# A change to a kernel

A Trainium2 kernel in Tile. Each change is traced through the code before it is run; then its result is given, and at the end why.

## The inputs

From the reference program:

~~~python
D_MODEL = 1024
BATCH = 1
SEQ = 1024
DEPTH = 1
HEAD_DIM = 64
A_GROUPS = 12
A_WIDTH = A_GROUPS * HEAD_DIM
A_CHUNK = 128
B_BLOCKS = 12
B_WIDTH = 768
B_BLOCK_DIM = B_WIDTH // B_BLOCKS
B_CONV = 4
RG_C = 8.0
C_HEADS = 12
C_WIDTH = C_HEADS * HEAD_DIM
C_CONFIGS = ((128, 1), (512, 4), (2048, 16))
ATT_BLOCK = 128
N_BUCKETS = 32
MAX_DISTANCE = 2048
N_BRANCH = 3
D_FF = 2816
FFN_CONV = 3
EPS = 1e-6
NEG_INF = -1e30
IN_COLS = 2 * A_WIDTH + 2 * B_WIDTH + 3 * C_WIDTH + N_BRANCH * D_MODEL
kernel_name = "hybrid_gated_parallel_mixers"
_first_inputs = setup_inputs
~~~

The reference program's inputs, by name, type and shape:

~~~text
x: float32 [1, 1024, 1024]
c: float32 [1, 1024]
w_ada: float32 [1, 1024, 6144]
b_ada: float32 [1, 6144]
norm1: float32 [1, 1024]
w_in: float32 [1, 1024, 8448]
a_ln: float32 [1, 768]
a_ws: float32 [1, 12, 128, 128]
a_bs: float32 [1, 12, 128]
b_conv_w: float32 [1, 4, 768]
b_conv_b: float32 [1, 768]
b_wa: float32 [1, 12, 64, 64]
b_ba: float32 [1, 768]
b_wx: float32 [1, 12, 64, 64]
b_bx: float32 [1, 768]
b_lam: float32 [1, 768]
rel_table: float32 [32, 12]
p_a: float32 [1, 768, 1024]
p_b: float32 [1, 768, 1024]
p_c: float32 [1, 768, 1024]
w_out: float32 [1, 1024, 1024]
norm2: float32 [1, 1024]
f_wgate: float32 [1, 1024, 2816]
f_wup: float32 [1, 1024, 2816]
f_conv_w: float32 [1, 3, 2816]
f_conv_b: float32 [1, 2816]
f_wdown: float32 [1, 2816, 1024]
final_norm: float32 [1024]
~~~

## The kernel

This version passes the check below. Parts that the changes do not touch are left out, as marked.

~~~python
import math
from contextlib import ExitStack
import numpy as np
import concourse.bass as bass
import concourse.tile as tile
from concourse import mybir
from concourse._compat import with_exitstack
from concourse.masks import make_identity
F32 = mybir.dt.float32
F32R = mybir.dt.float32r
BF16 = mybir.dt.bfloat16
AF = mybir.ActivationFunctionType
OP = mybir.AluOpType
PSUM = bass.MemoryType.PSUM
DRAM = bass.MemoryType.DRAM
P = 128
S = 1024
D = 1024
KD = D // P
NT = S // P
HALF = 512
W = 768
KW = W // P
NH = 12
# ... lines 25 to 27 left out
EPS = 1e-6
COL = dict(au=0, av=768, bx=1536, bg=2304, cq=3072, ck=3840, cv=4608, z=5376)
RW = 384
CSPLIT = 4
# ... lines 32 to 41 left out
def shape_constants():
# ... lines 43 to 46 left out
    add = np.zeros((2, RW), np.float32)
    for cfg, (ok, dil) in enumerate(((near, 1), (near | hop, 4))):
        bucket = _t5_bucket(np.maximum(delta, 0) * dil)
        onehot[bucket[ok], cfg, np.arange(RW)[ok]] = 1.0
        add[cfg] = np.where(ok, 0.0, BIG)
    add[1] += np.where(near & hop, -math.log(2.0), 0.0).astype(np.float32)
    return {"k_onehot": onehot, "k_add": np.ascontiguousarray(np.broadcast_to(add[None], (P, 2, RW)))}
def bcast_rows(ap, parts, n):
    return bass.AP(tensor=ap.tensor, offset=ap.offset, ap=[[0, parts], [1, n]])
@with_exitstack
def trunk(ctx: ExitStack, tc: tile.TileContext, I: dict, out: bass.AP, dbg=None):
    nc = tc.nc
    pe, act, dve, pool = nc.tensor, nc.scalar, nc.vector, nc.gpsimd
    for n in ("w_ada", "b_ada", "norm1", "w_in", "a_ln", "a_ws", "a_bs", "b_conv_w", "b_conv_b", "b_wa", "b_ba",
              "b_wx", "b_bx", "b_lam", "p_a", "p_b", "p_c", "w_out", "norm2", "f_wgate", "f_wup", "f_conv_w",
              "f_conv_b", "f_wdown", "x"):
        I[n] = I[n][0]
    x = I["x"]
    const = ctx.enter_context(tc.tile_pool(name="const", bufs=1))
    dram = ctx.enter_context(tc.tile_pool(name="dram", bufs=1, space=DRAM))
    ring = ctx.enter_context(tc.tile_pool(name="ring", bufs=1))
# ... lines 68 to 78 left out
    z_scr = {n: rows_scr(n, KW) for n in ("au", "bx", "bg")}
    qk_scr = {n: [dram.tile(sh, F32, name=f"{n}{h}_scr") for h in range(NH)]
              for n, sh in (("q", [2, 2, HD, S]), ("k", [2, HD, S]))}
    g_scr = rows_scr("g", 3 * KD)
    o_scr = {b: rows_scr(f"o{b}", KW) for b in "abc"}
    x2_scr = rows_scr("x2", NT)
    ff_scr = rows_scr("ff", KF)
    def rstd_of(ms, eps_, pl):
        t = pl.tile([P, 1], F32, name="rstd", tag="rstd", bufs=4)
        pool.tensor_scalar(t, ms, eps_, None, op0=OP.add)
        pool.tensor_tensor(t, t, mhalf[:, :1], op=OP.pow)
        return t
    def split_to(h, l, src, l_eng, h_eng=None):
        if h_eng is dve:
            dve.tensor_copy(h, src)
        else:
            act.activation(h, src, AF.Copy)
        l_eng.tensor_tensor(l, src, h.bitcast(F32), op=OP.subtract)
    def kview(w, c0, n, r0=0, r1=None):
        return w[r0:r1, c0:c0 + n].rearrange("(k p) c -> p k c", p=P)
    def raw_tile(view, shape):
        raw = ring.tile([P] + shape, F32, tag="raw", bufs=4, name="raw")
        nc.sync.dma_start(raw, view)
        return raw
    def ring_split(src, shape, l_eng):
        h = ring.tile([P] + shape, F32R, tag="wh", bufs=8, name="wh")
        l = ring.tile([P] + shape, F32R, tag="wl", bufs=8, name="wl")
        split_to(h, l, src, l_eng)
        return h, l
# ... lines 108 to 154 stand in the diff
            j = 0
            for k in range(4):
                th, tl = tcomb[tn][k]
                for a, b in ((wh, th), (wh, tl), (wl, th)):
# ... lines 159 to 165 stand in the diff
            pass
    def unit_ts(gb, tcomb, views, ot):
        raws = [raw_tile(v, [4, 256]) for v in views]
# ... lines 169 to 176 stand in the diff
                    banks[t2][bk] = gb()
                if outs[t2] is None:
                    outs[t2] = ot()
                for i in range(2):
                    t = 2 * t2 + i
                    sl = slice(t * P, t * P + P)
                    j = 0
                    for k in range(4):
                        th, tl = tcomb[tn][k]
                        wh, wl = wc[k // 2]
                        for a, b in ((th, wh), (th, wl), (tl, wh)):
                            pe.matmul(banks[t2][bk][:, 256 * i:256 * i + 256], a[:, sl], b[:, k % 2, :],
# ... lines 189 to 195 stand in the diff
    def gb1(bk=None):
        return pp.tile([P, HALF], F32, tag="g", bufs=6, name="g")
    def mb1():
# ... lines 199 to 227 stand in the diff
        pool.memset(rows, 0.0)
        r0 = 0
        for n_, ap in parts:
            nc.gpsimd.dma_start(rows[r0:r0 + ap.shape[0]], ap)
            at[n_] = r0
            r0 += ap.shape[0]
        return rows
    def vec(n_):
        return I[n_].rearrange("(k p) -> k p", p=P)
    def taps(n_):
        return I[n_].rearrange("j (k p) -> (j k) p", p=P)
    rows0 = row_block([("b_ada", vec("b_ada")), ("norm1", vec("norm1")), ("norm2", vec("norm2")),
                       ("b_conv_w", taps("b_conv_w")), ("b_conv_b", vec("b_conv_b")), ("b_ba", vec("b_ba")),
                       ("b_bx", vec("b_bx")), ("b_lam", vec("b_lam"))], "rows0")
    rows1 = row_block([("f_conv_w", taps("f_conv_w")), ("f_conv_b", vec("f_conv_b")), ("a_bs", I["a_bs"])], "rows1")
    act.activation(crow, crow, AF.Silu)
    pt = mb1()
    pe.transpose(pt[:, :8], crow, ident[:8, :8])
    cond = const.tile([P, 8], F32, name="cond")
    dve.tensor_copy(cond, pt[:, :8])
    cols = []
    for rows in (rows0, rows1):
        pt = mb1()
        pe.transpose(pt[:, :P], rows, ident)
        col = const.tile([P, P], F32, name=f"cols{len(cols)}")
        dve.tensor_copy(col, pt[:, :P])
        cols.append(col)
# ... lines 255 to 258 left out
    def ada_part(pl, third, q):
        acc = pl.tile([P, 256], F32, tag="adaa", bufs=1, name="adaa")
        col = third * D + 256 * q
        for kh in range(2):
            wt = raw_tile(kview(I["w_ada"], col, 256, 512 * kh, 512 * kh + 512), [4, 256])
            for i in range(4):
                k = 4 * kh + i
                if k == 0:
                    dve.tensor_scalar(acc, wt[:, i], cond[:, k:k + 1], None, op0=OP.mult)
                else:
                    dve.scalar_tensor_tensor(acc, wt[:, i], cond[:, k:k + 1], acc, op0=OP.mult, op1=OP.add)
        return acc
    def ada_cols(pl, dst, third, q):
        acc = ada_part(pl, third, q)
        pt = mb1()
        for j in range(2):
            pe.matmul(pt[:, j:j + 1], acc[:, j * P:(j + 1) * P], ones[:, 0:1], start=True, stop=True)
        dve.tensor_tensor(dst[:, 2 * q:2 * q + 2], pt[:, 0:2], c0("b_ada", 8 * third + 2 * q, 2), op=OP.add)
    def rms(xt, pl, junk):
        ms = pl.tile([P, 1], F32, tag="ms", bufs=4, name="ms")
        act.activation(junk, xt, AF.Square, scale=1.0 / math.sqrt(D), accum_out=ms)
        return rstd_of(ms, EPS, pl)
    mod1 = const.tile([P, 2, 8], F32, name="mod1")
    mod2 = const.tile([P, 2, 8], F32, name="mod2")
    def scale_cols(mod, norm, q):
# ... lines 284 to 301 stand in the diff
        for k in range(1, KD):
            dve.scalar_tensor_tensor(acc, early[third, q, k], cond[:, k:k + 1], acc, op0=OP.mult, op1=OP.add)
        pt = mb1()
# ... lines 305 to 318 stand in the diff
            for i in range(4):
# ... lines 320 to 357 stand in the diff
                    post(m, j + i)
                    continue
                if post:
                    post(m)
                nc.scalar.dma_start(dst[j + i], m.rearrange("p a b -> p (a b)"))
            if between:
                between.pop(0)()
    def func(f, scale=1.0):
        return lambda m: act.activation(m, m, f, scale=scale)
    def project_rows(j):
        cc = [512 * j, 512 * j + 256]
        dsts = [(v_scr, COL["cv"], c, None) if c < W else (av_scr, COL["av"], c - W, AF.Gelu_apprx_tanh) for c in cc]
        views = [kview(I["w_in"], col + c, 256, 512 * kh, 512 * kh + 512)
                 for (_, col, c, _) in dsts for kh in range(2)]
        outs = unit_ts(gb1, tcomb, views, ot2)
        for t2 in range(2):
            for m, (dst, _, c, f) in zip(outs[t2], dsts):
                if f:
                    act.activation(m, m, f)
                for h in range(2):
                    r0 = h * HALF + 2 * t2 * P
                    nc.scalar.dma_start(dst[r0:r0 + 2 * P, c:c + 256].rearrange("(a p) c -> p a c", p=P),
                                        m[:, h].rearrange("p (a c) -> p a c", a=2))
    def bias_tables(pl):
        onehot = pl.tile([NB, 2, RW], F32, name="onehot")
        nc.gpsimd.dma_start(onehot, I["k_onehot"])
        rel = pl.tile([NB, NH], F32, name="rel")
        nc.gpsimd.dma_start(rel, I["rel_table"])
        relx = pl.tile([NB, NH, NB], F32, name="relx")
        dve.tensor_scalar(relx, rel[:, :, None].to_broadcast([NB, NH, NB]), -1.0, None, op0=OP.mult)
        for cfg in range(2):
            addt = pl.tile([P, RW], F32, tag="addt", bufs=2, name="addt")
            nc.gpsimd.dma_start(addt, I["k_add"][:, cfg, :])
            for g in range(3):
# ... lines 392 to 394 left out
                t = pl.tile([P, RW], F32, tag="btab", bufs=2, name="btab")
                dve.tensor_tensor(t, pt[:, :RW], addt, op=OP.add)
                nc.scalar.dma_start(b_scr[cfg * NH + 4 * g:cfg * NH + 4 * g + 4, :]
                                    .rearrange("h (i u) -> (h i) u", u=RW), t)
    def recurrence_consts(rg):
        lam = c0("b_lam", 0, KW)
        sp = rg.tile([P, KW], F32, name="sp")
# ... lines 402 to 405 left out
        dve.tensor_scalar(sp, zz, 0.0, None, op0=OP.max)
        dve.tensor_tensor(zz, zz, lam, op=OP.min)
        act.activation(zz, zz, AF.Exp)
        dve.tensor_scalar(w2, zz, 2.0, None, op0=OP.add)
# ... lines 410 to 412 left out
        dve.tensor_scalar(zz, w2, 2.0 / 19, 2.0 / 17, op0=OP.mult, op1=OP.add)
        for j in range(15, 0, -2):
            dve.tensor_tensor(zz, zz, w2, op=OP.mult)
            dve.tensor_scalar(zz, zz, 2.0 / j, None, op0=OP.add)
        dve.tensor_tensor(zz, zz, w_, op=OP.mult)
        dve.tensor_tensor(sp, sp, zz, op=OP.add)
        spp = rg.tile([P, KW], F32, name="spp")
        spn = rg.tile([P, KW], F32, name="spn")
        dve.tensor_scalar(spp, sp, 8.0, None, op0=OP.mult)
        dve.tensor_scalar(spn, sp, -8.0, None, op0=OP.mult)
        return spp, spn
    def recurrence(rg, ct, spp, spn):
# ... lines 425 to 429 left out
        nc.sync.dma_start(xp[:, 3:], z_scr["bx"][ct])
        bd = rg.tile([P, 2, P], F32, tag="bd", bufs=1, name="bd")
        pool.memset(bd, 0.0)
        for g, wn in enumerate(("b_wa", "b_wx")):
            for b in range(2):
                nc.sync.dma_start(bd[64 * b:64 * b + 64, g, 64 * b:64 * b + 64], I[wn][2 * ct + b])
        xv = rt("xv", "xv")[:, :S]
        dve.tensor_scalar(xv, xp[:, 3:], c0("b_conv_w", 3 * KW + ct), c0("b_conv_b", ct), op0=OP.mult, op1=OP.add)
        for j in range(3):
            dve.scalar_tensor_tensor(xv, xp[:, j:j + S], c0("b_conv_w", j * KW + ct), xv, op0=OP.mult, op1=OP.add)
        rr = rt("rr", "rr")[:, :S]
        ii = rt("ii", "ii")[:, :S]
        for g, (dst, bn) in enumerate(((rr, "b_ba"), (ii, "b_bx"))):
            for h in range(2):
                pt = mb1()
                pe.matmul(pt, bd[:, g, :], xv[:, HALF * h:HALF * h + HALF], start=True, stop=True)
                act.activation(dst[:, HALF * h:HALF * h + HALF], pt, AF.Sigmoid, bias=c0(bn, ct))
        aa = rt("xp", "aa")[:, :S]
        th = rt("th", "th")[:, :S]
        act.activation(aa, rr, AF.Exp, scale=spn[:, ct:ct + 1])
        act.activation(th, rr, AF.Tanh, scale=spp[:, ct:ct + 1])
        dve.tensor_tensor(rr, aa, aa, op=OP.mult)
        dve.scalar_tensor_tensor(th, rr, 1.0, th, op0=OP.add, op1=OP.mult)
# ... lines 453 to 457 left out
        dve.tensor_tensor_scan(hs, aa, xv, 0.0, op0=OP.mult, op1=OP.add)
        gg = rt("rr", "gg")[:, :S]
        nc.sync.dma_start(gg, z_scr["bg"][ct])
        dve.tensor_tensor(gg, gg, hs, op=OP.mult)
        nc.sync.dma_start(o_scr["b"][ct], gg)
    def spatial_gating(sg):
        stats = sg.tile([P, NT, 2], F32, name="stats")
        for t in range(NT):
            row = sg.tile([P, D], F32, tag="vs", bufs=1, name="row")[:, :W]
# ... lines 467 to 472 left out
            rs = rstd_of(mv[:, 1:2], EPS, sg)
            pool.tensor_copy(stats[:, t, 0:1], mv[:, 0:1])
            pool.tensor_copy(stats[:, t, 1:2], rs)
# ... lines 476 to 479 left out
        for ct in range(KW):
            rows = slice(ct * P, ct * P + P)
            wr = sg.tile([P, 2, P], F32, tag="wr", bufs=1, name="wr")
            nc.sync.dma_start(wr, I["a_ws"][2 * ct:2 * ct + 2].rearrange("g t s -> t g s"))
# ... lines 484 to 490 left out
            nc.sync.dma_start(lnb, bcast_rows(I["a_ln"][rows], P, P))
            vs = sg.tile([P, NT, P], F32, tag="vs", bufs=1, name="vs")
            nc.sync.dma_start(vs, av_scr[:, rows].rearrange("(t p) c -> p t c", p=P))
            for t in range(NT):
                dve.tensor_scalar(vs[:, t, :], vs[:, t, :], stats[:, t, 0:1], stats[:, t, 1:2], op0=OP.subtract,
                                  op1=OP.mult)
            dve.tensor_tensor(vs, vs, lnb[:, None, :].to_broadcast([P, NT, P]), op=OP.mult)
            uu = sg.tile([P, S], F32, tag="uu", bufs=1, name="uu")
            nc.sync.dma_start(uu, z_scr["au"][ct])
            sv = sg.tile([P, NT, P], F32, tag="sv", bufs=1, name="sv")
            for i in range(2):
                pt = mb1()
                pe.matmul(pt, wst[:, i, :], vs[:, :, HD * i:HD * i + HD], start=True, stop=True)
                act.activation(sv[:, :, HD * i:HD * i + HD], pt.rearrange("p (n c) -> p n c", c=HD), AF.Identity,
                               bias=c1("a_bs", 2 * ct + i))
            for h in range(2):
                pt = mb1()
                for n in range(4):
                    pe.transpose(pt[:, n * P:(n + 1) * P], sv[:, 4 * h + n, :], ident)
                sl = slice(HALF * h, HALF * h + HALF)
                dve.tensor_tensor(uu[:, sl], uu[:, sl], pt, op=OP.mult)
            nc.sync.dma_start(o_scr["a"][ct], uu)
    g_rows = {2: dram.tile([1, D], F32, name="g1_scr"), 5: dram.tile([1, D], F32, name="g2_scr")}
    def ada_row(pl, third, q, bank):
        row = pl.tile([1, 256], F32, tag="grow", bufs=1, name="grow")
        c = third * D + q * 256
        nc.sync.dma_start(row, I["b_ada"][c:c + 256].rearrange("(o n) -> o n", o=1))
        acc = ada_part(pl, third, q)
        pt = bank()
        pe.matmul(pt[0:1, :256], ones[:, 0:1], acc, start=True, stop=True)
        dve.tensor_tensor(row, row, pt[0:1, :256], op=OP.add)
# ... lines 522 to 528 stand in the diff
        recurrence(rg, 0, spp, spn)
        for j in range(3):
            project_rows(j)
            recurrence(rg, 1 + j, spp, spn)
        project(COL["au"], z_scr["au"], func(AF.Gelu_apprx_tanh))
        recurrence(rg, 4, spp, spn)
        recurrence(rg, 5, spp, spn)
    with tc.tile_pool(name="sg", bufs=1) as sg, tc.tile_pool(name="hl", bufs=1) as hlp:
        def store_heads(name, ix, j, t):
            for i in range(2):
                nc.scalar.dma_start(qk_scr[name][2 * j + i][ix], t[HD * i:HD * i + HD, :])
        def parts(m, scale, eng):
            mf = m.rearrange("p a b -> p (a b)")
            h = hlp.tile([P, S], F32R, tag="hl", bufs=2, name="hl")
            act.activation(h, mf, AF.Copy, scale=scale)
            h = h.bitcast(F32)
            if scale == 1.0:
                eng.tensor_tensor(mf.bitcast(F32R), mf, h, op=OP.subtract)
            else:
                eng.scalar_tensor_tensor(mf.bitcast(F32R), mf, scale, h, op0=OP.mult, op1=OP.subtract)
            return h, mf
        def post_q(m, j):
            for c, src in enumerate(parts(m, -0.125, dve)):
                store_heads("q", (1, c), j, src)
                dst = hlp.tile([P, S], F32, tag="hl", bufs=2, name="hlp")
                act.activation(dst.rearrange("p (t r i) -> p t r i", t=NT, r=4),
                               src.rearrange("p (t i r) -> p t r i", t=NT, r=4), AF.Copy)
                store_heads("q", (0, c), j, dst)
        def post_k(m, j):
            for c, src in enumerate(parts(m, 1.0, pool)):
                store_heads("k", (c,), j, src)
        project(COL["z"], g_scr, func(AF.Sigmoid), j1=4)
        spatial_gating(sg)
        project(COL["cq"], None, post_q)
        project(COL["ck"], None, post_k)
    hd_s = ctx.enter_context(ExitStack())
    hd = hd_s.enter_context(tc.tile_pool(name="hd", bufs=1))
    with tc.tile_pool(name="ad", bufs=1) as ad:
        def late(a):
            third, q = (4, 3, 2)[a // 4], a % 4
            if third == 2:
                ada_row(ad, 2, q, mb1)
            else:
                ada_cols(ad, mod2[:, 4 - third, :], third, q)
        project(COL["z"], g_scr, func(AF.Sigmoid), [lambda a=a: (late(a), late(a + 1)) for a in range(0, 12, 2)], 4, 16)
        for q in range(2):
            scale_cols(mod2, "norm2", q)
    def load_head(h):
        def tl():
            return hd.tile([P, 2, S], F32R, tag="qk", bufs=2, name="qk") if h % 2 == 0 else \
                wk.tile([P, 2, S], F32R, tag="ot", bufs=2, name="qk")
        qq, kk = tl(), tl()
        nc.gpsimd.dma_start(qq, qk_scr["q"][h].rearrange("a c b s -> (c b) a s"))
        for i in range(2):
            nc.gpsimd.dma_start(kk[HD * i:HD * i + HD], qk_scr["k"][h].rearrange("c b s -> b c s"))
        qp, qn, kh, kl = qq[:, 0], qq[:, 1], kk[:, 0], kk[:, 1]
        bt = hd.tile([P, 2, 256], F32, tag="bt", bufs=2, name="bt")
        for cfg in range(2):
            row = b_scr[cfg * NH + h:cfg * NH + h + 1, :]
            for q in range(4):
                if cfg == 0:
                    src = bass.AP(tensor=row.tensor, offset=row.offset + 127 - q, ap=[[RW - 4, 32], [1, 256]])
                else:
                    src = bass.AP(tensor=row.tensor, offset=row.offset + 127 - 32 * q, ap=[[RW - 1, 32], [1, 256]])
                nc.sync.dma_start(bt[32 * q:32 * q + 32, cfg, :], src)
        return qp, qn, kh, kl, bt
    project(COL["z"], g_scr, func(AF.Sigmoid), (), 16, 20)
    head0 = load_head(0)
    project(COL["z"], g_scr, func(AF.Sigmoid), (), 20, 3 * KD)
    x1.close()
    ps1.close()
    ps2 = ctx.enter_context(ExitStack())
    pq = ps2.enter_context(tc.tile_pool(name="ps2", bufs=1, space=PSUM))
    ps2a = ctx.enter_context(ExitStack())
    pqa = ps2a.enter_context(tc.tile_pool(name="ps2a", bufs=1, space=PSUM, side="right"))
    def gbank(name="g"):
        return pq.tile([P, HALF], F32, tag="g", bufs=2, name=name)
    def tbank(name="t"):
        return pq.tile([P, HALF], F32, tag="t", bufs=2, name=name)
    def sbank(name="s"):
        return pqa.tile([P, HALF], F32, tag="s", bufs=2, name=name)
    def obank(name="o"):
        return pqa.tile([P, HALF], F32, tag="o", bufs=2, name=name)
    mp_s = ctx.enter_context(ExitStack())
    mrg = [mp_s.enter_context(tc.tile_pool(name=f"mrg{h}", bufs=1, side="right")) for h in range(2)]
    mp = mp_s.enter_context(tc.tile_pool(name="mp", bufs=1, side="right"))
    merged = [mp.tile([P, S], F32, tag="m", bufs=8, name="m") for _ in range(KD)]
    def oT(h):
        return mrg[h].tile([P, HALF], F32R, tag="oT", bufs=2 * KW, name="oT")
    def load_branch(b, h, ks):
        res = {}
        for k in ks:
            hh, ll = oT(h), oT(h)
            raw = ll.bitcast(F32)
            nc.sync.dma_start(raw, o_scr[b][k][:, HALF * h:HALF * h + HALF])
# ... lines 624 to 626 left out
    MORDER = [(0, 0), (1, 0), (0, 1), (1, 1)] + [(c, h) for c in range(2, 6) for h in range(2)] \
        + [(6, 0), (7, 0), (6, 1), (7, 1)]
    def merge(b, zi, emit, xs, then=None, k0=0, k1=KW, chunk=6):
# ... lines 630 to 632 left out
        def load(co):
            gate = raw_tile(g_scr[zi * KD + co], [S])
# ... lines 635 to 638 left out
        order = [(0, 0), (0, 1), (1, 0), (1, 1)] * (b == "a") + MORDER[4 * (b == "a"):]
        for at_, (co, h) in enumerate(order):
# ... lines 641 to 643 left out
            gate, ws = loaded[co]
# ... lines 645 to 647 left out
            for k in range(n):
                wh, wl = ws[k // g]
                xh, xl = xs[k0 + k, h]
# ... lines 651 to 662 left out
        dve.tensor_tensor(gate, pt, gate, op=OP.mult)
        pool.tensor_tensor(merged[co][:, sl], merged[co][:, sl], gate, op=OP.add)
    def load_values(ap, hp):
        rows = slice(P * hp, P * hp + P)
        v1 = ap.tile([P, NT, P], F32, tag="v1", bufs=2, name="v1")
# ... lines 668 to 674 left out
    def head_steps(ap, h, pairs):
# ... lines 676 to 684 left out
        def logits(s_):
# ... lines 686 to 705 left out
            for cfg, idx, of, n in todo:
                dve.tensor_tensor_reduce(out=pm[:, of:of + n], in0=sb[:, of:of + n], in1=bt[:, cfg, 256 - n:],
                                         scale=1.0, scalar=3e38, op0=OP.add, op1=OP.min,
                                         accum_out=stt[:, cfg, 0, idx:idx + 1])
                act.activation(pm[:, of:of + n], pm[:, of:of + n], AF.Exp, scale=-1.0,
                               bias=stt[:, cfg, 0, idx:idx + 1], accum_out=stt[:, cfg, 1, idx:idx + 1])
# ... lines 712 to 781 left out
        for s_ in range(7):
            yield h + DQ * s_, lambda s_=s_: logits(s_)
        yield h + DQ * 6 + 0.02, factors
        for s_ in range(7):
# ... lines 786 to 799 left out
    with tc.tile_pool(name="att", bufs=1) as ap, tc.manual_schedule(engines={mybir.EngineType.PE}):
        pairs, xlast = {}, {}
        fill = filler()
        steps = [(t, 1, f) for h in range(NH) for t, f in head_steps(ap, h, pairs)]
# ... lines 804 to 806 left out
        for _, _, f in sorted(steps, key=lambda x_: x_[:2]):
            f()
        for _ in fill:
# ... lines 810 to 819 left out
        raw = raw_tile(kview(I["p_c"], 256 * q, 256, CSPLIT * P, W), [KW - CSPLIT, 256])
        pc.append(ring_split(raw, [KW - CSPLIT, 256], (dve, pool)[q % 2]))
    for h in range(2):
        for co in range(KD):
            nc.sync.dma_start(mhl[co][h][1].bitcast(F32), g_scr[2 * KD + co][:, HALF * h:HALF * h + HALF])
    for h in range(2):
        for co in range(KD):
            sl = slice(HALF * h, HALF * h + HALF)
# ... lines 828 to 830 left out
            for k in range(KW - CSPLIT):
                wh, wl = pc[co // 2]
                xh, xl = xlast[CSPLIT + k, h]
                for a_, b_ in ((wh, xh), (wh, xl), (wl, xh)):
# ... lines 835 to 837 left out
            tmp = ring_tmp([HALF])
            dve.tensor_tensor(tmp, pt, ml.bitcast(F32), op=OP.mult)
            dve.tensor_tensor(tmp, merged[co][:, sl], tmp, op=OP.add)
            split_to(mh, ml, tmp, pool)
    mp_s.close()
    xc2p = x2s.enter_context(tc.tile_pool(name="xc2", bufs=1, side="right"))
    xc2 = {n: xc2m for n in mtag}
    xc2.update({n: xc2p for n in ("B11", "B21", "T1")})
    with tc.tile_pool(name="xh", bufs=1, side="right") as xh_:
        gl_s = ctx.enter_context(ExitStack())
        gl = gl_s.enter_context(tc.tile_pool(name="gl", bufs=1))
        g1b = gl.tile([P, D], F32, name="g1b")
        nc.sync.dma_start(g1b, bcast_rows(g_rows[2], P, D))
        tcomb2 = {n: [None] * 4 for n in ("B11", "B21", "B22", "T1", "T2", "T3", "T4")}
        xlow = [None] * KD
        for h in range(2):
            x2 = [gl.tile([P, D], F32, tag="x2", bufs=4, name="x2") for _ in range(4)]
            for i in range(4):
                nc.scalar.dma_start(x2[i], x[(4 * h + i) * P:(4 * h + i + 1) * P, :])
            for c in range(4):
                cs = slice(256 * c, 256 * c + 256)
                ws = []
                for kh in range(2):
                    raw = raw_tile(kview(I["w_out"], 256 * c, 256, 512 * kh, 512 * kh + 512), [4, 256])
                    ws += [ring_split(raw[:, 2 * p:2 * p + 2, :], [2, 256], (dve, pool)[p]) for p in range(2)]
                for i in range(4):
                    pt = gbank("go")
                    j = 0
                    for k in range(KD):
                        wh, wl = ws[k // 2]
                        mh, ml = mhl[k][h]
                        sl = slice(i * P, i * P + P)
                        for a_, b_ in ((mh, wh), (mh, wl), (ml, wh)):
                            pe.matmul(pt[:, :256], a_[:, sl], b_[:, k % 2, :], start=(j == 0), stop=(j == 3 * KD - 1))
                            j += 1
                    tmp = ring_tmp([256])
                    dve.tensor_tensor(tmp, pt[:, :256], g1b[:, cs], op=OP.mult)
                    dve.tensor_tensor(x2[i][:, cs], x2[i][:, cs], tmp, op=OP.add)
            for i in range(4):
                t = 4 * h + i
                nc.scalar.dma_start(x2_scr[t], x2[i])
                rs = rms(x2[i], gl, gl.tile([P, D], BF16, tag="junk", bufs=1, name="junk"))
                dve.tensor_scalar(x2[i], x2[i], rs, None, op0=OP.mult)
            def mod_t(k, dst):
# ... lines 882 to 884 left out
                if k % 2:
                    act.activation(dst, pt, AF.Identity, scale=mod2[:, 0, k:k + 1], bias=mod2[:, 1, k:k + 1])
                else:
                    dve.tensor_scalar(dst, pt, mod2[:, 0, k:k + 1], mod2[:, 1, k:k + 1], op0=OP.mult, op1=OP.add)
            if h == 0:
                for k in range(KD):
                    xlow[k] = xslot(xc2, "B22" if k >= 4 else "T4", F32, "xlow")
                    mod_t(k, xlow[k])
                    block(tcomb2, xc2, "B21" if k >= 4 else "B11", k % 4, xlow[k])
            else:
                b12, b22 = [[xh_.tile([P, HALF], F32, tag="xhi", bufs=8, name="xhi") for _ in range(4)]
                            for _ in range(2)]
                t1 = [xslot(xc2, "T3", F32, "t1") for _ in range(4)]
                t2 = [xslot(xc2, "B22", F32, "t2") for _ in range(4)]
                sub = lambda o_, a_, b_: dve.tensor_tensor(o_, a_, b_, op=OP.subtract)
                for kk in range(4):
                    mod_t(kk, b12[kk])
                    mod_t(kk + 4, b22[kk])
                    sub(t1[kk], b12[kk], xlow[kk])
                    block(tcomb2, xc2, "T1", kk, t1[kk], (dve, pool)[kk % 2])
                    sub(t2[kk], b22[kk], t1[kk])
                for kk in range(4):
                    block(tcomb2, xc2, "T2", kk, t2[kk], (dve, pool)[kk % 2])
                    sub(b12[kk], b22[kk], b12[kk])
                for kk in range(4):
                    block(tcomb2, xc2, "T3", kk, b12[kk], (dve, pool)[kk % 2])
                    sub(t2[kk], t2[kk], xlow[kk + 4])
                for n, src in (("T4", t2), ("B22", b22)):
                    for kk in range(4):
                        block(tcomb2, xc2, n, kk, src[kk], pool)
        gl_s.close()
    ps2.close()
    ps3 = ctx.enter_context(ExitStack())
    p3 = {bk: ps3.enter_context(tc.tile_pool(name=f"ps3{bk}", bufs=1, space=PSUM, side=side))
          for bk, side in (("x", "right"), ("z", "left"))}
    def gb3(bk="z"):
        pl = "x" if bk in "xy" else "z"
        return p3[pl].tile([P, HALF], F32, tag="g", bufs=4, name="g3")
    g2p = ctx.enter_context(tc.tile_pool(name="g2p", bufs=1))
    g2b = g2p.tile([P, D], F32, name="g2b")
    with tc.tile_pool(name="ff", bufs=1) as ff:
        for f0 in range(0, KF, 2):
            gp = [ff.tile([P, S + 2], F32, tag="gp", bufs=3, name="gp") for _ in range(2)]
# ... lines 928 to 936 stand in the diff
                    next(unit)
                    next(unit)
            run(gate)
            ys = []
            for i in range(2):
                y = ff.tile([P, S], F32, tag="y", bufs=2, name="y")
                ft = f0 + i
                dve.tensor_scalar(y, gp[i][:, 2:], c1("f_conv_w", 2 * KF + ft), c1("f_conv_b", ft), op0=OP.mult,
                                  op1=OP.add)
                for j in range(2):
                    dve.scalar_tensor_tensor(y, gp[i][:, j:j + S], c1("f_conv_w", j * KF + ft), y, op0=OP.mult,
                                             op1=OP.add)
                act.activation(y, y, AF.Gelu_apprx_tanh)
                ys.append(y)
            run(upper)
            for i in range(2):
                uf = up[i].rearrange("p a b -> p (a b)")
                dve.tensor_tensor(uf, uf, ys[i], op=OP.mult)
                nc.scalar.dma_start(ff_scr[f0 + i], uf)
            if f0 < 8:
                ada_row(ff, 5, f0 // 2, gb3)
        nc.sync.dma_start(g2b, bcast_rows(g_rows[5], P, D))
    ps3.close()
    p4 = ctx.enter_context(tc.tile_pool(name="ps4", bufs=1, space=PSUM))
    dn = ctx.enter_context(tc.tile_pool(name="dn", bufs=1))
    accs = [dn.tile([P, D], F32, tag="acc", bufs=NT, name="acc") for _ in range(NT)]
    lo, hi = slice(0, HALF), slice(HALF, D)
# ... lines 964 to 966 left out
    def dn_load(f, n):
        fr, wr = [[None, None] for _ in range(n)], [[None, None] for _ in range(n)]
        for half, s_ in enumerate((lo, hi)):
            for i in range(n):
                r = xslot(xc2, ("B11", "B21")[half], F32, "fr")
                nc.sync.dma_start(r, ff_scr[f + i][:, s_])
                fr[i][half] = r
                w = xslot(xc2, ("T1", "T2")[half], F32, "wr")
                nc.sync.dma_start(w, I["f_wdown"][(f + i) * P:(f + i + 1) * P, s_])
                (dve, pool)[i % 2].tensor_tensor(w, w, g2b[:, s_], op=OP.mult)
                wr[i][half] = w
        return fr, wr
    def t_split(src, l_eng):
        h, l = xslot(xc2, "T3", name="th"), xslot(xc2, "T4", name="tl")
        split_to(h, l, src, l_eng)
        return h, l
    def tblocks(fr):
        b = []
        for kk in range(2):
            b.append((fr[kk][0], fr[kk][1], fr[kk + 2][0], fr[kk + 2][1]))
        yield "B11", [t_split(x_[0], pool) for x_ in b]
        yield "B21", [t_split(x_[2], pool) for x_ in b]
        def tmp():
            return xslot(xc2, "B22", F32, "tt")
        t1 = [tmp() for _ in b]
        for t, x_ in zip(t1, b):
            dve.tensor_tensor(t, x_[1], x_[0], op=OP.subtract)
        yield "T1", [t_split(t, pool) for t in t1]
        t2 = [tmp() for _ in b]
        for t, u, x_ in zip(t2, t1, b):
            dve.tensor_tensor(t, x_[3], u, op=OP.subtract)
        yield "T2", [t_split(t, pool) for t in t2]
        yield "B22", [t_split(x_[3], pool) for x_ in b]
        t3 = [tmp() for _ in b]
        for t, x_ in zip(t3, b):
            dve.tensor_tensor(t, x_[3], x_[1], op=OP.subtract)
        yield "T3", [t_split(t, pool) for t in t3]
        t4 = [tmp() for _ in b]
        for t, u, x_ in zip(t4, t2, b):
            dve.tensor_tensor(t, x_[2], u, op=OP.subtract)
        yield "T4n", [t_split(t, pool) for t in t4]
    def wblocks(wr):
        b = []
        for kk in range(2):
            b.append((wr[kk][0], wr[kk + 2][0], wr[kk][1], wr[kk + 2][1]))
        sp = lambda s, e: ring_split(s, [HALF], e)
        yield [sp(x_[0], pool) for x_ in b]
        yield [sp(x_[1], pool) for x_ in b]
        def tmp():
            return ring.tile([P, HALF], F32, tag="raw", bufs=4, name="wt")
        s1 = [tmp() for _ in b]
        for t, x_ in zip(s1, b):
            pool.tensor_tensor(t, x_[2], x_[3], op=OP.add)
        yield [sp(t, dve) for t in s1]
        s2 = [tmp() for _ in b]
        for t, u, x_ in zip(s2, s1, b):
            pool.tensor_tensor(t, u, x_[0], op=OP.subtract)
        yield [sp(t, dve) for t in s2]
        s4 = [tmp() for _ in b]
        for t, u, x_ in zip(s4, s2, b):
            dve.tensor_tensor(t, x_[1], u, op=OP.subtract)
        yield [sp(t, dve) for t in s4]
        s3 = [tmp() for _ in b]
        for t, x_ in zip(s3, b):
            pool.tensor_tensor(t, x_[0], x_[2], op=OP.subtract)
        yield [sp(t, dve) for t in s3]
        yield [sp(x_[3], dve) for x_ in b]
    STEPS = (("x", 0, lo), ("y", 0, lo), ("z", 4, hi), ("x", 4, lo), ("z", 4, lo), ("x", 4, hi), ("x", 0, hi))
    def xb():
        return p4.tile([P, HALF], F32, tag="x", bufs=4, name="xb")
    def zb():
        return p4.tile([P, HALF], F32, tag="z", bufs=4, name="zb")
    CH = KF // 4
    for ch in range(CH):
# ... lines 1041 to 1043 left out
        banks = {}
        for (tn, ts_), ws, (bk, dt, dsl) in zip(tblocks(fr), wblocks(wr), STEPS):
# ... lines 1046 to 1061 left out
    fnb = ring.tile([P, D], F32, tag="raw", bufs=4, name="fnb")
    nc.sync.dma_start(fnb, bcast_rows(I["final_norm"], P, D))
    for t in range(NT):
        for dh, dsl in enumerate((lo, hi)):
# ... lines 1066 to 1068 left out
            for f_, w_ in zip(fs, wl_):
                th, tl = f_[t // 4]
                wh, wl = w_[dh]
# ... lines 1072 to 1077 left out
        rs = rms(accs[t], dn, xc2p.tile([P, D], BF16, tag="T1", bufs=8, name="junk"))
# ... lines 1079 to 1098 left out
~~~

## The check

Each version is built for the chip and then run in the instruction-level simulator with its race detector on. The run must end, and the outputs must be finite and agree with the reference within bounds. A version can fail by a data race, a semaphore race, a deadlock, NaN or inf, wrong values, a read of memory that it has not written, or a refusal by the build. The simulator fills memory that was never written with NaN and refuses most reads of bytes that still belong to an earlier tile. Tile gives a tile its slot at its first write; tiles of one tag take their slots in the order in which the code first writes them, while other ready work may be reordered; a deadlock over slots is found when the kernel is built.

## Change 1, to the kernel above

~~~diff
--- before.py
+++ after.py
@@ -108,47 +108,44 @@
     def ring_tmp(shape):
         return ring.tile([P] + shape, F32, tag="st", bufs=3, name="st")
     def weight_combos(a11, a12, a21, a22, shape, engs=(pool, dve, pool, dve), l_engs=(dve, pool)):
+        src = {"A11": a11, "A12": a12, "A22": a22}
+        formed = {"S1": (a21, OP.add, a22), "S2": ("S1", OP.subtract, a11), "S3": (a11, OP.subtract, a21),
+                  "S4": (a12, OP.subtract, "S2")}
         j = [0]
-        def sp(src):
+        def get(name):
+            if name not in src:
+                x_, op, y_ = formed[name]
+                s_ = src[name] = ring_tmp(shape)
+                engs[int(name[1]) - 1].tensor_tensor(s_, src.get(x_) if isinstance(x_, str) else x_,
+                                                     src.get(y_) if isinstance(y_, str) else y_, op=op)
             j[0] += 1
-            return ring_split(src, shape, l_engs[j[0] % len(l_engs)])
-        yield "A11", sp(a11)
-        yield "A12", sp(a12)
-        s1 = ring_tmp(shape)
-        engs[0].tensor_tensor(s1, a21, a22, op=OP.add)
-        yield "S1", sp(s1)
-        s2 = ring_tmp(shape)
-        engs[1].tensor_tensor(s2, s1, a11, op=OP.subtract)
-        yield "S2", sp(s2)
-        s3 = ring_tmp(shape)
-        engs[2].tensor_tensor(s3, a11, a21, op=OP.subtract)
-        yield "S3", sp(s3)
-        yield "A22", sp(a22)
-        s4 = ring_tmp(shape)
-        engs[3].tensor_tensor(s4, a12, s2, op=OP.subtract)
-        yield "S4", sp(s4)
+            return ring_split(src[name], shape, l_engs[j[0] % len(l_engs)])
+        return get
     ORDER = (("A11", "B11", "x"), ("A12", "B21", "y"), ("S1", "T1", "z"), ("S2", "T2", "x"), ("S3", "T3", "x"),
              ("A22", "T4", "w"), ("S4", "B22", "z"))
-    def unit_evac(step, banks, m0, m1):
-        if step == 0:
+    EARLY_ORDER = (ORDER[0], ORDER[2], ORDER[1]) + ORDER[3:]
+    def unit_evac(wn, banks, m0, m1):
+        if wn == "A11":
             act.activation(m0[0], banks["x"], AF.Copy)
-        elif step == 1:
+        elif wn == "A12":
             dve.tensor_tensor(m0[0], banks["y"], m0[0], op=OP.add)
-        elif step == 3:
+        elif wn == "S2":
             act.activation(m0[1], banks["x"], AF.Copy)
-        elif step == 4:
+        elif wn == "S3":
             act.activation(m1[0], banks["x"], AF.Copy)
             dve.tensor_tensor(m1[1], banks["z"], m1[0], op=OP.add)
-        elif step == 5:
+        elif wn == "A22":
             dve.tensor_tensor(m1[0], m1[0], banks["w"], op=OP.subtract)
-        elif step == 6:
+        elif wn == "S4":
             dve.tensor_tensor(m0[1], banks["z"], m0[1], op=OP.add)
-    def unit_ws(gb, tcomb, v0, v1, m0, m1):
-        r0 = raw_tile(v0, [KD, P])
-        r1 = raw_tile(v1, [KD, P])
+    def unit_raw(v0, v1):
+        return raw_tile(v0, [KD, P]), raw_tile(v1, [KD, P])
+    def unit_ws(gb, tcomb, raws, m0, m1, order=ORDER):
+        r0, r1 = raws
         banks = {}
-        wc = weight_combos(r0[:, :4, :], r0[:, 4:, :], r1[:, :4, :], r1[:, 4:, :], [4, P])
-        for step, ((wn, (wh, wl)), (_, tn, bk)) in enumerate(zip(wc, ORDER)):
+        get = weight_combos(r0[:, :4, :], r0[:, 4:, :], r1[:, :4, :], r1[:, 4:, :], [4, P])
+        for wn, tn, bk in order:
+            wh, wl = get(wn)
             fresh = bk not in banks
             if fresh:
                 banks[bk] = gb(bk)
@@ -159,7 +156,7 @@
                     pe.matmul(banks[bk], a[:, k, :], b, start=(fresh and j == 0), stop=(j == 11),
                               skip_group_check=True)
                     j += 1
-            unit_evac(step, banks, m0, m1)
+            unit_evac(wn, banks, m0, m1)
             yield
     def run(unit):
         for _ in unit:
@@ -169,8 +166,8 @@
         parts = [weight_combos(*[r[:, 2 * p:2 * p + 2, :] for r in raws], [2, 256]) for p in range(2)]
         banks = [{}, {}]
         outs = [None, None]
-        for step, (_, tn, bk) in enumerate(ORDER):
-            wc = [next(g)[1] for g in parts]
+        for wn, tn, bk in ORDER:
+            wc = [g(wn) for g in parts]
             for t2 in range(2):
                 fresh = bk not in banks[t2]
                 if fresh:
@@ -189,7 +186,7 @@
                                       start=(fresh and i == 0 and j == 0), stop=(j == 11), skip_group_check=True)
                             j += 1
                 m0, m1 = outs[t2]
-                unit_evac(step, banks[t2], (m0[:, 0], m0[:, 1]), (m1[:, 0], m1[:, 1]))
+                unit_evac(wn, banks[t2], (m0[:, 0], m0[:, 1]), (m1[:, 0], m1[:, 1]))
         return outs
     ps1 = ctx.enter_context(ExitStack())
     pp = ps1.enter_context(tc.tile_pool(name="ps1", bufs=1, space=PSUM))
@@ -199,29 +196,37 @@
         return pp.tile([P, HALF], F32, tag="m", bufs=2, name="m")
     x1 = ctx.enter_context(ExitStack())
     xc = {n: x1.enter_context(tc.tile_pool(name=f"xc1{n}", bufs=1, side="right"))
-          for n in ("B11", "B21", "T1", "B22", "T4", "T3", "T2")}
+          for n in ("B11", "B21", "T1", "B22", "T4", "T3")}
+    wk_s = ctx.enter_context(ExitStack())
+    wk = wk_s.enter_context(tc.tile_pool(name="wk", bufs=1))
+    def ot2():
+        t = wk.tile([P, 2, 2, HALF], F32, tag="ot", bufs=2, name="ot")
+        return t[:, 0], t[:, 1]
     def xslot(pl, tag, dt=F32R, name="xs"):
         return (pl[tag] if isinstance(pl, dict) else pl).tile([P, HALF], dt, tag=tag, bufs=8, name=name)
     st = ctx.enter_context(ExitStack())
     init = st.enter_context(tc.tile_pool(name="init", bufs=1))
     crow = init.tile([8, P], F32, name="crow")
     nc.scalar.dma_start(crow, I["c"].rearrange("o (k p) -> (o k) p", p=P))
+    xh_s = ctx.enter_context(ExitStack())
+    xh = xh_s.enter_context(tc.tile_pool(name="xh", bufs=1, side="right"))
     early = {}
-    xr = {}
-    for q, third, tag in ((0, 1, "T2"), (0, 0, "T3"), (1, 1, "B22"), (1, 0, "T1")):
-        if tag == "B22":
-            xr = {(k, 0): xslot(xc, "T4", F32, "xr") for k in range(KD)}
-        if True:
+    def load_early(q):
+        for third, tag in ((1, "T3"), (0, "B22")):
             for k in range(KD):
                 w = xslot(xc, tag, F32, "adaw")
                 c = third * D + q * HALF
                 nc.sync.dma_start(w, I["w_ada"][k * P:(k + 1) * P, c:c + HALF])
                 early[third, q, k] = w
+    load_early(0)
     xts = []
     for t in range(NT):
-        xt = init.tile([P, D], F32, tag="xt", bufs=8, name="xt")
+        xt = (init if t < 4 else xh).tile([P, D], F32, tag="xt", bufs=4, name="xt")
         nc.sync.dma_start(xt, x[t * P:(t + 1) * P, :])
         xts.append(xt)
+    first = [unit_raw(kview(I["w_in"], COL["bx"] + j * P, P), kview(I["w_in"], COL["bx"] + (j + 1) * P, P))
+             for j in (0, 2)]
+    load_early(1)
     at = {}
     def row_block(parts, name):
         rows = init.tile([P, P], F32, name=name)
@@ -284,18 +289,14 @@
         sl = slice(4 * q, 4 * q + 4)
         dve.scalar_tensor_tensor(mod[:, 0, sl], mod[:, 0, sl], 1.0, c0(norm, 4 * q, 4), op0=OP.add, op1=OP.mult)
     tcomb = {n: [None] * 4 for n in ("B11", "B21", "B22", "T1", "T2", "T3", "T4")}
-    def block(tco, pl, name, kk, src, l_eng=pool, h_eng=None):
-        h, l = xslot(pl, name), xslot(pl, name)
+    def block(tco, pl, name, kk, src, l_eng=pool, h_eng=None, pair=False):
+        if pair:
+            hl = pl[name].tile([P, 2, HALF], F32R, tag=name, bufs=4, name="xs")
+            h, l = hl[:, 0], hl[:, 1]
+        else:
+            h, l = xslot(pl, name), xslot(pl, name)
         split_to(h, l, src, l_eng, h_eng)
         tco[name][kk] = (h, l)
-    def token_combos(tco, pl, kk, b11, b12, b21, b22, steps=("T1", "T2", "T3", "T4"), eng=None):
-        e = eng or dve
-        t1, t2, t3, t4 = [ring_tmp([HALF]) for _ in range(4)]
-        e.tensor_tensor(t1, b12, b11, op=OP.subtract)
-        e.tensor_tensor(t2, b22, t1, op=OP.subtract)
-        e.tensor_tensor(t3, b22, b12, op=OP.subtract)
-        e.tensor_tensor(t4, t2, b21, op=OP.subtract)
-        return dict(T1=t1, T2=t2, T3=t3, T4=t4)
     def early_cols(dst, third, q):
         acc = ring_tmp([HALF])
         dve.tensor_scalar(acc, early[third, q, 0], cond[:, 0:1], None, op0=OP.mult)
@@ -305,14 +306,24 @@
         for j in range(4):
             pe.matmul(pt[:, j:j + 1], acc[:, j * P:(j + 1) * P], ones[:, 0:1], start=True, stop=True)
         dve.tensor_tensor(dst[:, 4 * q:4 * q + 4], pt[:, 0:4], c0("b_ada", 8 * third + 4 * q, 4), op=OP.add)
-    for q in range(2):
+    def early_mod(q):
         early_cols(mod1[:, 0, :], 1, q)
         early_cols(mod1[:, 1, :], 0, q)
         scale_cols(mod1, "norm1", q)
+    def modulate(eng, dst, src, k):
+        if eng is act:
+            act.activation(dst, src, AF.Identity, scale=mod1[:, 0, k:k + 1], bias=mod1[:, 1, k:k + 1])
+        else:
+            eng.tensor_scalar(dst, src, mod1[:, 0, k:k + 1], mod1[:, 1, k:k + 1], op0=OP.mult, op1=OP.add)
+    early_mod(0)
+    xr = {}
+    for k in range(0, KD, 2):
+        pair = xc["T4"].tile([P, 2, HALF], F32, tag="T4", bufs=4, name="xr")
+        xr[k, 0], xr[k + 1, 0] = pair[:, 0], pair[:, 1]
     for h in range(2):
         for i in range(4):
             t = 4 * h + i
-            rs = rms(xts[t], init, init.tile([P, D], BF16, tag="junk", bufs=2, name="junk"))
+            rs = rms(xts[t], init, init.tile([P, D], BF16, tag="junk", bufs=1, name="junk"))
             dve.tensor_scalar(xts[t], xts[t], rs, None, op0=OP.mult)
         for k in range(KD):
             pt = gb1()
@@ -320,38 +331,66 @@
                 pe.transpose(pt[:, i * P:(i + 1) * P], xts[4 * h + i][:, k * P:(k + 1) * P], ident)
             if h:
                 if k % 2 == 0:
-                    pair = init.tile([P, 2, HALF], F32, tag="xt", bufs=8, name="xr1")
+                    pair = init.tile([P, 2, HALF], F32, tag="xt", bufs=4, name="xr1")
                 xr[k, h] = pair[:, k % 2]
-            if k % 2 and h:
-                act.activation(xr[k, h], pt, AF.Identity, scale=mod1[:, 0, k:k + 1], bias=mod1[:, 1, k:k + 1])
+            if k >= 4:
+                act.activation(xr[k, h], pt, AF.Copy)
+                continue
+            modulate(act if k % 2 else dve, xr[k, h], pt, k)
+            if h == 0:
+                block(tcomb, xc, "B11", k, xr[k, 0], (dve, pool)[k % 2])
             else:
-                dve.tensor_scalar(xr[k, h], pt, mod1[:, 0, k:k + 1], mod1[:, 1, k:k + 1], op0=OP.mult, op1=OP.add)
-            if h == 0:
-                block(tcomb, xc, "B21" if k >= 4 else "B11", k % 4, xr[k, 0], (dve, pool)[k % 2])
+                t1 = ring_tmp([HALF])
+                dve.tensor_tensor(t1, xr[k, 1], xr[k, 0], op=OP.subtract)
+                block(tcomb, xc, "T1", k, t1, (dve, pool)[k % 2])
+    xh_s.close()
+    xc["T2"] = x1.enter_context(tc.tile_pool(name="xc1T2", bufs=1, side="right"))
+    ms_ = [ot2(), ot2()]
+    units = [unit_ws(gb1, tcomb, r, (m0[:, 0], m0[:, 1]), (m1[:, 0], m1[:, 1]), EARLY_ORDER)
+             for r, (m0, m1) in zip(first, ms_)]
+    for _ in range(2):
+        for u in units:
+            next(u)
+    early_mod(1)
+    b11, b12 = [[xr[k, h] for k in range(4)] for h in range(2)]
+    b21, b22 = [[xr[k, h] for k in range(4, KD)] for h in range(2)]
     for kk in range(4):
-        b11, b12, b21, b22 = xr[kk, 0], xr[kk, 1], xr[kk + 4, 0], xr[kk + 4, 1]
-        t1 = ring_tmp([HALF])
-        dve.tensor_tensor(t1, b12, b11, op=OP.subtract)
-        block(tcomb, xc, "T1", kk, t1, (pool, dve)[kk % 2])
-        block(tcomb, xc, "B22", kk, b22, pool)
-        dve.tensor_tensor(b12, b22, b12, op=OP.subtract)
-        dve.tensor_tensor(b22, b12, b11, op=OP.add)
-        block(tcomb, xc, "T2", kk, b22, dve)
-        t4 = ring_tmp([HALF])
-        dve.tensor_tensor(t4, b22, b21, op=OP.subtract)
-        block(tcomb, xc, "T3", kk, b12, dve, dve)
-        block(tcomb, xc, "T4", kk, t4, pool)
+        modulate(dve, b21[kk], b21[kk], kk + 4)
+        block(tcomb, xc, "B21", kk, b21[kk], (pool, dve)[kk % 2])
+    for u in units:
+        next(u)
+    for kk in range(4):
+        modulate(act if kk % 2 else dve, b22[kk], b22[kk], kk + 4)
+        dve.tensor_tensor(b12[kk], b22[kk], b12[kk], op=OP.subtract)
+        t2 = ring_tmp([HALF])
+        dve.tensor_tensor(t2, b12[kk], b11[kk], op=OP.add)
+        block(tcomb, xc, "T2", kk, t2, (pool, dve)[kk % 2])
+        t4 = ring_tmp([HALF]) if kk == 3 else b21[kk]
+        dve.tensor_tensor(t4, t2, b21[kk], op=OP.subtract)
+        b21[kk] = t4
+    for u in units:
+        next(u)
+    for kk in range(4):
+        block(tcomb, xc, "T3", kk, b12[kk], (pool, dve)[kk % 2])
+    for u in units:
+        next(u)
+    for kk in range(4):
+        block(tcomb, xc, "T4", kk, b21[kk], (pool, dve)[kk % 2], pair=True)
+    for u in units:
+        next(u)
+    for kk in range(4):
+        block(tcomb, xc, "B22", kk, b22[kk], (pool, dve)[kk % 2])
+    for u in units:
+        run(u)
     st.close()
-    wk_s = ctx.enter_context(ExitStack())
-    wk = wk_s.enter_context(tc.tile_pool(name="wk", bufs=1))
-    def ot2():
-        t = wk.tile([P, 2, 2, HALF], F32, tag="ot", bufs=2, name="ot")
-        return t[:, 0], t[:, 1]
+    for j, mm in enumerate(ms_):
+        for i, m in enumerate(mm):
+            nc.scalar.dma_start(z_scr["bx"][2 * j + i], m.rearrange("p a b -> p (a b)"))
     def project(col, dst, post, between=(), j0=0, j1=KW):
         between = list(between)
         for j in range(j0, j1, 2):
             m0, m1 = ot2()
-            run(unit_ws(gb1, tcomb, kview(I["w_in"], col + j * P, P), kview(I["w_in"], col + (j + 1) * P, P),
+            run(unit_ws(gb1, tcomb, unit_raw(kview(I["w_in"], col + j * P, P), kview(I["w_in"], col + (j + 1) * P, P)),
                         (m0[:, 0], m0[:, 1]), (m1[:, 0], m1[:, 1])))
             for i, m in enumerate((m0, m1)):
                 if dst is None:
@@ -522,7 +561,7 @@
         nc.sync.dma_start(g_rows[third][:, q * 256:q * 256 + 256], row)
     with tc.tile_pool(name="bt", bufs=1) as btp:
         bias_tables(btp)
-        project(COL["bx"], z_scr["bx"], None)
+        project(COL["bx"], z_scr["bx"], None, (), 4)
     project(COL["bg"], z_scr["bg"], func(AF.Gelu_apprx_tanh))
     with tc.tile_pool(name="rg", bufs=1) as rg:
         spp, spn = recurrence_consts(rg)
@@ -928,9 +967,9 @@
             for g in gp:
                 pool.memset(g[:, :2], 0.0)
             up = [ff.tile([P, 2, HALF], F32, tag="up", bufs=3, name="up") for _ in range(2)]
-            gate = unit_ws(gb3, tcomb2, kview(I["f_wgate"], f0 * P, P), kview(I["f_wgate"], (f0 + 1) * P, P),
+            gate = unit_ws(gb3, tcomb2, unit_raw(kview(I["f_wgate"], f0 * P, P), kview(I["f_wgate"], (f0 + 1) * P, P)),
                            *[(g[:, 2:2 + HALF], g[:, 2 + HALF:]) for g in gp])
-            upper = unit_ws(gb3, tcomb2, kview(I["f_wup"], f0 * P, P), kview(I["f_wup"], (f0 + 1) * P, P),
+            upper = unit_ws(gb3, tcomb2, unit_raw(kview(I["f_wup"], f0 * P, P), kview(I["f_wup"], (f0 + 1) * P, P)),
                             *[(u[:, 0], u[:, 1]) for u in up])
             if f0 == 0:
                 for unit in (gate, upper):
~~~

### Trace

1. The diff in order.
 - `weight_combos` changes from a generator to a `get(name)` closure. It forms S1 to S4 lazily into `ring_tmp` tiles (tag "st").
 - `EARLY_ORDER` runs A11, S1, A12, S2, S3, A22, S4, and `unit_evac` is keyed by weight name. `unit_raw` is split out and `unit_ws` takes raws and an order.
 - `unit_ts` calls `g(wn)`.
 - The pool for T2 is opened later, `wk` is opened before `init`, and a new pool `xh` sits on the right. `load_early(q)` uses tags T3 and B22. x tiles are split between `init` and `xh`, and four raws are loaded early.
 - `block` gains `pair`; `token_combos` is dropped; `early_mod` and `modulate` are added. xr of half 0 lives in pairs of tag T4.
 - The token loop is interleaved with two suspended units. Their outputs go to `z_scr["bx"][0..3]`, `project` of bx starts at 4, and the FFN callers use `unit_raw`.

2. Lazy operands in `get`. S2 is `("S1", OP.subtract, a11)` and S4 is `(a12, OP.subtract, "S2")`. In both orders S1 precedes S2 and S2 precedes S4, so `src.get` returns a tile each time. The engine index `int(name[1]) - 1` gives 0 to 3, matching the removed `engs[0]`..`engs[3]`. A11, A12 and A22 are in `src` from the start, so nothing unformed is read.

3. Evacuation under `EARLY_ORDER`. Bank z is opened by S1 before y. m0[0] is written at A11 from x, and A12 adds y. S2 copies x into m0[1], S3 copies x into m1[0] and adds z (S1 only so far) into m1[1]. A22 subtracts w, and S4 adds z into m0[1]. Moving S1 one place ahead changes no sum, since x, y, z and w are distinct banks.

4. PSUM banks of tag "g", `bufs=6`. After two rounds the units hold x, x, z, z. A12 takes y, y, which makes six. The y banks free after their evacuation, and w, w take those at A22. `early_mod(1)` uses `mb1`, tag "m", two banks. This fits.

5. Space on the two sides. `xh` holds 4 × 4 KiB = 16 KiB and closes before T2's pool (8 × 2 KiB = 16 KiB) opens in its place. `init` drops four xt tiles and one junk tile (18 KiB), while `wk` adds 2 × 8 KiB = 16 KiB during that phase. Growth is not positive.

6. Tags T3 and B22. `load_early(0)` fills eight slots of each, and `load_early(1)` refills them once `early_mod(0)` has read them. That call needs `cond` (a scalar-queue DMA) and `cols` (gpsimd DMAs), neither queued behind the sync loads. The T3 blocks come after `early_mod(1)`, and so do the B22 blocks. No cycle.

7. Tag "raw", `bufs=4`. `first` holds all four until both units end. Do other users come between? `ada_part` and `project` come only after `run(u)`. No fifth raw is wanted in between.

8. Tag T4, four pair slots. Pairs (0,1) and (2,3) hold b11 and free after the t2 adds. The T4 blocks kk = 0 and 1 take them. Block 2 takes pair (4,5), already read by blocks 0 and 1. Block 3 needs pair (6,7), which must not still be its own source. That accounts for `t4 = ring_tmp([HALF]) if kk == 3 else b21[kk]`: the kk = 3 result moves to tag "st". The T4 side works, and "st" now has to carry one more tile.

9. Tag "st" is `ring.tile(... tag="st", bufs=3 ...)`, unchanged. Who holds its slots at that moment? Before the units begin, t1 for k = 0..3 and the accumulators of `early_mod(0)` are each consumed and released.
 - Round 1, A11 for both units: no "st" tile.
 - Round 2, S1 for both units: `s_ = src[name] = ring_tmp(shape)` twice. Two slots are taken, called a (unit 0) and b (unit 1). Each S1 is read by its split, and again when S2 is formed.
 - `early_mod(1)`: `acc = ring_tmp([HALF])` for third 1 takes slot c and frees it after its four matmuls. The accumulator for third 0 takes c again. Fine.
 - Round 3, A12: `src` already has it; no "st" tile. S1 of both units is still live.

10. The T2 loop. kk = 0: `t2 = ring_tmp([HALF])` takes c, `block(... "T2" ...)` splits it, and `dve.tensor_tensor(t4, t2, b21[kk], ...)` writes in place into b21[0], so c frees. kk = 1 and 2 go the same way. kk = 3: t2 takes c; then t4 is a fresh "st" tile whose first write is an instruction that reads t2. Live at that point are S1 of unit 0 in a, S1 of unit 1 in b, and t2 in c. All three slots are held, and t4 is a fourth tile.

11. Can any of the three be freed first? c is released only after the last reader of t2, which is the very subtraction that waits for t4's slot. a and b are released after `get("S2")` reads S1, and that runs in the `for u in units: next(u)` after the loop. S2 itself opens with `ring_tmp(shape)`, so it needs an "st" slot too. Its first write follows t4's in the code, and tiles of one tag take their slots in that order. So S2 waits behind t4, t4 waits for a, b or c, a and b wait for S2, and c waits for t4. The cycle is closed.

12. Could reordering help? Even if unrelated work moves, the first writes within "st" run S1, S1, acc, acc, t2 × 4, t4, S2. No order of other engines releases a slot, and no engine choice matters. The two units share the tag, since `ring_tmp` belongs to one pool. The cycle holds on every schedule.

13. The remaining places. In `unit_ts` both parts share "st": S1, S1, S2 fill three slots; S1 of part 0 frees for the second S2; S3 uses the remaining slot and frees for the next. The pool subtraction of S3 reads raws only. `project(..., (), 4)` continues at j = 4 after the stored blocks 0 to 3. The FFN callers keep the same views.

14. Weighing. Values, banks, space and the other tags show no fault. The one fault found is certain: four live tiles in the three-slot tag "st" at kk = 3 of the T2 loop, with each release behind the blocked write. It is met when the build allocates slots, before any simulation. The forecast is a deadlock at build.

Verdict before the run: it deadlocks (chance of passing: 4 in 100).

### Result

The version deadlocked.

~~~text
DeadlockException: Deadlock detected!
Tile raw_1021 (needed by I-1022, InstDMACopy from kernel.py::101) is waiting for a slot of tag 'raw' (without tag= or offset=, a tile's tag is its name) of pool 'ring' (bufs=4); all of that tag's slots are held by raw_269, raw_271, raw_273, raw_275.
Tile st_772 (needed by I-773, InstTensorTensor from kernel.py::369) is waiting for a slot of tag 'st' (without tag= or offset=, a tile's tag is its name) of pool 'ring' (bufs=3); all of that tag's slots are held by st_612, st_631, st_766.
Tile bd_2112 (needed by I-2113, InstMemset from kernel.py::471) is waiting for a slot of tag 'bd' (without tag= or offset=, a tile's tag is its name) of pool 'rg' (bufs=1); all of that tag's slots are held by bd_1620.
If the tiles on a line above must be live at the same time, raise bufs= for their tag or give some of them another tag.
  line 1134, in kernel: with tile.TileContext(nc, schedule_with_timeline_sim=True) as tc:
~~~

## Trying a fix

Steps 9 to 11 found it: `st_772` is the kk = 3 `t4`, and `st_612`, `st_631`, `st_766` are both S1 tiles and t2. `raw_1021` and `bd_2112` wait downstream. The repair here keeps `t4` outside "st"; the idle "junk" slot fits.

~~~diff
--- before.py
+++ after.py
@@ -366,5 +366,5 @@
         dve.tensor_tensor(t2, b12[kk], b11[kk], op=OP.add)
         block(tcomb, xc, "T2", kk, t2, (pool, dve)[kk % 2])
-        t4 = ring_tmp([HALF]) if kk == 3 else b21[kk]
+        t4 = init.tile([P, HALF], F32, tag="junk", bufs=1, name="t4") if kk == 3 else b21[kk]
         dve.tensor_tensor(t4, t2, b21[kk], op=OP.subtract)
         b21[kk] = t4
~~~

The subtraction can now run and free t2, so S2 of unit 0 takes that slot, its S1 frees, and unit 1 follows. "junk" is last used in `rms`, is 2 KiB for BF16 [P, D] and for F32 [P, HALF], and lives until `st.close()` after the T4 blocks. No space is added. The risk left is a second fault that the deadlock hid, such as a race around the reopened right side or in left-out lines. Chance of passing: 85 in 100.

The patched version passed the check.

The run confirms that moving one tile out of "st" ends the deadlock, with outputs within bounds in the simulator; the patched version was not run on a chip. The patch cures the fault and keeps every part of the change. It only makes `t4` wait for the last `rms` use of "junk", which comes earlier anyway. Raising `bufs` of "st" to 4 is another place to mend only if SBUF has room for 2 KiB more in `ring` in every later phase, which is not counted here.

## Why change 1 failed

The deciding rule is slot assignment at first write, in code order within a tag, and it comes from the check's description. A tile whose first write reads the last slot's holder cannot take that slot. Before the change no unit was suspended here: the token loop finished before any `unit_ws` began, so no S1 had to be held while the token scratch took its slots.

On a chip. The build stops while the instructions are being ordered, so no program exists and nothing reaches a chip.

The trace in hindsight. Steps 9 to 12 decided it, and they rest on printed lines. One statement is too strong: step 7 has all four raws held until both units end, but each unit's `r1` is last read at A22, before S4. Step 7's finding that "raw" closes no cycle of its own stands, since its holders are stuck behind "st" and in the code no fifth raw comes before `run(u)`. The patched version passed with only `t4` moved, so no second fault was hidden behind this one as far as the check sees.

To carry over. When a change suspends units between steps and takes scratch from a shared tag in the gaps, count the tiles each suspended unit still holds. Add the new tiles that must be live together at the worst trip, and any tile that a unit must write before it can release one, and compare the sum with `bufs`. A sum above `bufs` is a deadlock where every holder's release waits, directly or through slot order, for the blocked write; where some holder can be released without it, the write only waits.
